# A change to a kernel

A Trainium2 kernel in raw Bass. Each change is traced through the code before it is run; then its result is given, and at the end why.

## The inputs

From the reference program:

~~~python
D_MODEL = 1024
BATCH = 1
SEQ = 512
DEPTH = 1
N_MIXERS = 3
NORM_EPS = 1e-6
RW_HEAD = 64
RW_HEADS = D_MODEL // RW_HEAD
RW_WIDTH = RW_HEADS * RW_HEAD
RW_DECAY_RANK = 64
RW_AAA_RANK = 64
RW_VRES_RANK = 32
RW_GN_EPS = 64e-5
SSD_EXPAND = 2
SSD_WIDTH = SSD_EXPAND * D_MODEL
SSD_HEAD = 64
SSD_HEADS = SSD_WIDTH // SSD_HEAD
SSD_GROUPS = 8
SSD_STATE = 128
SSD_CONV = 4
SSD_CHUNK = 128
SSD_CONV_DIM = SSD_WIDTH + 2 * SSD_GROUPS * SSD_STATE
SB_HEAD = 64
SB_HEADS = D_MODEL // SB_HEAD
SB_WIDTH = SB_HEADS * SB_HEAD
SB_BLOCK = 128
SB_SCALE = 1.0 / math.sqrt(SB_HEAD)
CTX_LEN = 256
GRID_W = 64
F_WIDTH = D_MODEL // 2
F_GROUPS = 4
F_GROUP_DIM = F_WIDTH // F_GROUPS
HEAD_DIM = 64
NA_WIDTH = D_MODEL - F_WIDTH
NA_HEADS = NA_WIDTH // HEAD_DIM
MIX_WIDTH = F_WIDTH + NA_WIDTH
IN_COLS = 2 * F_WIDTH + 4 * NA_WIDTH
WIN_ROWS_MAX = 8
WIN_COLS = 16
EPS = 1e-6
NEG_INF = -1e30
_drawn_inputs = setup_inputs
def setup_inputs(seed=0):
    out = dict(first_inputs(seed))
    for name, value in second_inputs(seed + 1).items():
        if name != "x":
            out[name + "_2"] = value
    return out
def setup_inputs(seed=0):
    import zlib
    import numpy as np
    out = dict(_drawn_inputs(seed))
    spreads = {}
    factors = {'l0_w_up': 5.234,
     'l0_k_k': 3.035,
     'l0_gn_b': 8.0,
     'norm_g_2': 7.303,
     'b_ada_2': 3.648,
     'q_norm_g_2': 8.0,
     'k_norm_g_2': 8.0,
     'rel_bias_2': 46.808}
    for name, (base, spread) in spreads.items():
        noise = np.random.default_rng([zlib.crc32(name.encode()), seed]).standard_normal(out[name].shape)
        drawn = base * np.exp(spread * noise) if base else spread * noise
        out[name] = __import__('jax').numpy.asarray(drawn.astype(out[name].dtype))
    for name, factor in factors.items():
        out[name] = (out[name] * factor).astype(out[name].dtype)
    return out
~~~

## The kernel

This version passes the check below. Parts that the changes do not touch are left out, as marked.

~~~python
import math
from contextlib import ExitStack
import numpy as np
import concourse.bass as bass
from concourse import mybir
T, D, P = 512, 1024, 128
KT, NT = D // P, T // P
PAIRS, HEADS, HD = 8, 16, 64
BLK = 16
LEVELS = 2
CH, NE = 64, T // 64
BATCHES, UNITS = 4, 16
ORDER = [(e, hb) for hb in range(2) for e in range(3)] + [(e, hb) for e in range(3, NE) for hb in range(2)]
GROUPS = len(ORDER)
PLACE = {eh: g for g, eh in enumerate(ORDER)}
DONE_BY = [max(PLACE[e, hb] for e in (2 * j, 2 * j + 1) for hb in range(2)) + 1 for j in range(NT)]
CTX, NAH, GW, GH = 256, 8, 64, 8
# ... lines 18 to 45 left out
        at, w = CONST[name]
# ... lines 47 to 69 left out
    at = np.concatenate([np.arange(GH, GH + 252), np.arange(1, 4), [0]])
# ... lines 71 to 75 left out
def rwkv_then_grid_block(nc, x, vecs, consts, dft_t, near, w_in, w_up, a_up, w_out,
# ... lines 77 to 79 left out
    MUL, ADD, SUB, MAX = ALU.mult, ALU.add, ALU.subtract, ALU.max
    stack = ExitStack()
    with stack:
        def sem(name):
            return stack.enter_context(nc.semaphore(name))
# ... lines 85 to 115 left out
        ident, heads1, gram_mask = con("ident"), con("heads"), con("gram")
# ... lines 117 to 122 left out
        rstd = small(4)
        ssq = small(4)
# ... lines 125 to 129 left out
        MODS = small(48).rearrange("p (c k) -> p c k", k=2)
        GSC = small(16).rearrange("p (c k) -> p c k", k=2)
        CST = small(8)
        MXN = small(32)
        SUMS = small(80)
# ... lines 135 to 142 left out
        KB = roomA.take(4096).rearrange("p (c t) -> p c t", c=KT)
# ... lines 144 to 146 left out
        V_ = roomA.take(4096)
        V = V_.rearrange("p (t n) -> p t n", t=NT)
# ... lines 149 to 154 left out
        XI = [roomA.take(4096).rearrange("p (c t) -> p c t", c=KT) for _ in range(2)]
# ... lines 156 to 161 left out
        WMU = KB[:, 6:8, :].rearrange("p c t -> p (c t)").rearrange("p (k n) -> p k n", k=KT)
# ... lines 163 to 188 left out
        XSG = [ROOT[0].rearrange("p (s c n) -> p s c n", s=2, c=4)] + [XS[:, g % 4] for g in range(1, GROUPS)]
        GMG = [arena[:, at:at + 1024].rearrange("p (h c n) -> p h c n", h=2, c=4) for at in (lts_at, lts_at + 1024)] +\
            [GM[g % 4] for g in range(2, GROUPS)]
# ... lines 192 to 214 left out
        XN = xn_flat.rearrange("p (t n) -> p t n", t=NT)
# ... lines 216 to 223 left out
        XR = arena[:, xr_at:xr_at + 4096].rearrange("p (t n) -> p t n", t=NT)
# ... lines 225 to 238 left out
        X1 = arena[:, b0:b0 + 4096].rearrange("p (t n) -> p t n", t=NT)
# ... lines 240 to 264 left out
        PT = [datt.take(512) for _ in range(4)]
        RGATE = GX[:, 0:512].rearrange("p (c n) -> p c n", c=4)
        RSUM = GX[:, 512:1024]
        FIN = DROOT[1]
        bank_full = [sem(f"bank_full{b}") for b in range(8)]
        bank_free = [sem(f"bank_free{b}") for b in range(8)]
        weights_here = [sem(f"weights_here{s}") for s in range(3)]
        consts_rest = sem("consts_rest")
        consts_here, ups_here, x_again, ctx_here, rel_here, wx_here = [
            sem(n) for n in ("consts_here", "ups_here", "x_again", "ctx_here", "rel_here", "wx_here")]
        x_here = [sem(f"x_here{t}") for t in range(NT)]
# ... lines 276 to 282 stand in the diff
            sem(n) for n in ("csum_ready", "decays_ready", "kmod_ready", "rk_ready", "kappa_ready",
                             "bonus_done")]
        xn_rounded, xn_split, weights_split_d = sem("xn_rounded"), sem("xn_split"), sem("weights_split_d")
        w4_ready, w4n_ready, fo_mixed = sem("w4_ready"), sem("w4n_ready"), sem("fo_mixed")
        mx_rounded, mx_split, mx_split_d, w2_rounded, w2_split = [
            sem(n) for n in ("mx_rounded", "mx_split", "mx_split_d", "w2_rounded", "w2_split")]
        weights_rounded, weights_split, mix_rough, mix_rounded = [
            sem(n) for n in ("weights_rounded", "weights_split", "mix_rough", "mix_rounded")]
        vectors_ready, gate_tanh, c_tanh = [sem(n) for n in ("vectors_ready", "gate_tanh", "c_tanh")]
        y_zeroed, ab_ready, inverted, expanded = [sem(n) for n in ("y_zeroed", "ab_ready", "inverted", "expanded")]
        inv_out = [sem(f"inv_out{b}") for b in range(2)]
        lt_back = [sem(f"lt_back{b}") for b in range(2)]
        lt_out = [sem(f"lt_out{i}") for i in range(2)]
        inv_back = [sem(f"inv_back{b}") for b in range(2)]
        mods_block, pv_done, sums_inverted = sem("mods_block"), sem("pv_done"), sem("sums_inverted")
        sums_spread = sem("sums_spread")
        mods_copied = sem("mods_copied")
        z_ready, y_ready, x_grown, x_added = [[sem(f"{n}{l}") for l in range(LEVELS)] for n in
                                              ("z_ready", "y_ready", "x_grown", "x_added")]
        rhs_ready, values_made, rhs_copied, sa_ready, sa_copied, v_beside, y_made, s_made, s_updated, y_copied = [
            sem(n) for n in ("rhs_ready", "values_made", "rhs_copied", "sa_ready", "sa_copied", "v_beside", "y_made", "s_made",
                             "s_updated", "y_copied")]
        centred, gn_squared, gn_sums, gn_root, y_normed, bv_ready, y_gated = [
            sem(n) for n in ("centred", "gn_squared", "gn_sums", "gn_root", "y_normed", "bv_ready", "y_gated")]
        n2_root, cn_root, cn_ready, xn_ready, mods_ready, pads_ready, gdiag_ready = [
            sem(n) for n in ("n2_root", "cn_root", "cn_ready", "xn_ready", "mods_ready", "pads_ready", "gdiag_ready")]
        qk_squared, qk_done = sem("qk_squared"), sem("qk_done")
        gate2_tanh, bm_ready, masked, out_ready, folded, sines_out = [
            sem(n) for n in ("gate2_tanh", "bm_ready", "masked", "out_ready", "folded", "sines_out")]
        def cols(w, a, n):
            return w.rearrange("(k p) n -> p k n", p=P)[:, :, a:a + n], w.shape[0] // P, n
        stream = [cols(w_in, 4 * D, P)]
        for first in (D, 0):
            stream += [cols(w_in, first + P * b, P) for b in range(KT)]
        stream += [cols(w_in, 2 * D + 256 * b, 256) for b in range(4)]
        split_g = len(stream)
        stream += [cols(w_in, 3 * D + P * b, P) for b in range(KT)]
# ... lines 320 to 333 left out
        class Steps:
            def __init__(self, eng, s):
                self.eng, self.s, self.n = eng, s, 0
            def did(self, ins):
                ins.then_inc(self.s, 1)
                self.n += 1
            def wait(self):
                self.eng.wait_ge(self.s, self.n)
            def own(self, ins):
                self.did(ins)
                self.wait()
# ... lines 345 to 352 left out
        def stored(eng, key):
            b, n = where[key]
            eng.wait_ge(bank_free[b], n)
# ... lines 356 to 363 left out
        PU = NT * NAH // 2
# ... lines 365 to 375 left out
        MODS_BY = {g: {} for g in range(-1, GROUPS + 5)}
# ... lines 377 to 381 left out
        def _(pe):
# ... lines 383 to 389 left out
            def out_bank(key, b):
                if uses[b]:
                    pe.wait_ge(bank_free[b], uses[b])
                uses[b] += 1
                where[key] = (b, uses[b])
                return banks[b]
            turn = [0]
            def next_bank(key, n=6):
                turn[0] = (turn[0] + 1) % n
                return out_bank(key, turn[0])
            def full(ins, key):
                ins.then_inc(bank_full[where[key][0]], 1)
                block_key[taken[0] - 1] = key
# ... lines 403 to 406 left out
                    pe.wait_ge(weights_split_d, SPLIT_D.index(taken[0]) + 1)
                weights()
                i = (taken[0] - 1) % 3
                return WLO[i], WHI[i]
            def split_product(o, w_lo, w_hi, x_lo, x_hi, k):
                wk = slice(k * P, (k + 1) * P)
                mm(o[:, :], w_hi[:, wk], x_hi, start=(k == 0), stop=False)
                mm(o[:, :], w_hi[:, wk], x_lo, start=False, stop=False)
                return mm(o[:, :], w_lo[:, wk], x_hi, start=False, stop=(k == KT - 1))
            def accumulate(o, lhs, rhs, n=KT):
                for k in range(n):
# ... lines 418 to 435 stand in the diff
            full(last, "low")
            pe.wait_ge(consts_rest, 16)
            def turn_norm(c):
                pe.wait_ge(k_spread, c + 1)
                o = out_bank(("kn", c), 6)
                for t in range(NT):
                    last = nc.tensor.transpose(o[:, t * P:(t + 1) * P], KNORM[c][:, t * P:(t + 1) * P], ident)
                full(last, ("kn", c))
            for m, name in ((2, "k"), (3, "r")):
                for c in range(KT):
                    lo, hi = split_weights()
                    o = next_bank((name, c))
# ... lines 448 to 451 left out
                    full(last, (name, c))
                    if m == 3:
                        pe.wait_ge(k_squared, c + 1)
                        o = next_bank(("kss", c))
                        for t in range(NT):
# ... lines 457 to 464 left out
            bonus_bank = out_bank("bonus", 7)
            def bonus(c):
# ... lines 467 to 473 left out
                else:
                    full(last, "bonus")
            def first_l(c):
                pe.wait_ge(ab_ready, c + 1)
                o = [next_bank(("lt", c, h)) for h in range(2)]
                for j in range(NT):
                    at = slice(j * P, (j + 1) * P)
                    for h in range(2):
                        last = mm(o[h][:, at], AB[side[h], c, at], AR[side[h], 0, c, at], start=True, stop=True,
                                  skip_group_check=True)
                        if j == NT - 1:
                            last.then_inc(bank_full[where["lt", c, h][0]], 1)
            for c in range(KT):
                o = [next_bank((name, c)) for name in ("w", "a")]
# ... lines 488 to 494 left out
                o = next_bank(("v", b, h))
                for i in range(2):
                    t = 2 * h + i
                    last = accumulate(o[:, i * 256:(i + 1) * 256], lambda k: XI[0][:, k, t * P:(t + 1) * P],
# ... lines 499 to 501 left out
                full(last, ("v", b, h))
# ... lines 503 to 508 left out
            def gram(g):
                e, hb = ORDER[g]
                at = slice(e * CH, (e + 1) * CH)
                o = [out_bank(("gram", g, h), 4 + h) for h in range(2)]
                for i in range(4):
                    c = 4 * hb + i
                    for s in range(2):
                        for h in range(2):
                            src = (AB, KB)[s]
                            last = mm(o[h][side[h ^ s ^ 1], i * P:(i + 1) * P], src[side[h], c, at], AR[side[h], :, c, at],
                                      start=True, stop=True, skip_group_check=True)
                            if i == 3 and s == 1:
                                last.then_inc(bank_full[4 + h], 1)
            def turned(g):
                e, hb = ORDER[g]
                at = slice(e * CH, (e + 1) * CH)
                o = [out_bank(("turn", g, h), 4 + h) for h in range(2)]
                for i in range(4):
                    for s in range(2):
                        for h in range(2):
                            src = (AB, KB)[s]
                            last = mm(o[h][side[h ^ s ^ 1], i * CH:(i + 1) * CH], src[side[h], 4 * hb + i, at],
                                      ident[side[h], side[h]], start=True, stop=True, skip_group_check=True)
                            if i == 3 and s == 1:
                                last.then_inc(bank_full[4 + h], 1)
# ... lines 534 to 566 left out
            def rhs_values(g, i):
                e, hb = ORDER[g]
                if i == 0:
                    pe.wait_ge(rhs_copied, g) if g else stored(pe, ("g", 6))
                    pe.wait_ge(x_added[0], min(g + 2, GROUPS))
# ... lines 572 to 590 left out
            def scan_sa(g):
# ... lines 592 to 595 left out
                if g:
                    pe.wait_ge(s_updated, min(g, GROUPS - 2))
# ... lines 598 to 630 left out
            def modulation(n):
                w = weights()
                if n == 0:
                    out_bank("mods", MODS_BANK)
# ... lines 635 to 649 left out
            def turn_y(j, piece):
# ... lines 651 to 654 left out
                name, src = ("yT", YT[j]) if piece % 2 == 0 else ("bT", V[:, j, :])
                o = out_bank((name, j, h), 3 if j < 2 else ((3, 0, 1, 2), (1, 2, 7, 4))[j - 2][piece])
                ov = o.rearrange("p (a k e t) -> p a k e t", a=2, k=2, e=2)
                for a in range(2):
                    for e in range(2):
                        first = (h * 512 + e * 256 if src is YT[j] else e * 512 + h * 256) + a * P
                        last = nc.tensor.transpose(ov[:, a, :, e, :], src[:, first:first + P], ident)
                last.then_inc(bank_full[where[name, j, h][0]], 1)
            def mods_here(g, k):
                n = MODS_BY[g].get(k)
                if n is None:
# ... lines 666 to 670 left out
            for c in range(KT):
                lo, hi = split_weights()
                o = next_bank(("g", c)) if c < 6 else out_bank(("g", c), (6, 1)[c - 6])
# ... lines 674 to 677 left out
                full(last, ("g", c))
                if c == 5:
                    pe.wait_ge(kappa_ready, KT)
                if c in (5, 6):
                    gram(c - 5)
# ... lines 683 to 687 left out
            def project_y(t, h, i):
# ... lines 689 to 693 left out
                if i == 0:
                    out_bank(("o", t, h), OUT_BANKS[t, h]) if (t, h) in OUT_BANKS else next_bank(("o", t, h))
# ... lines 696 to 701 left out
            for g in range(-1, GROUPS + 2):
                now, nxt, old = 0 <= g < GROUPS, g + 1 < GROUPS, 0 < g <= GROUPS
                if nxt:
                    off_product(g + 1, 0)
                elif old:
                    for i in range(4):
                        rhs_values(g - 1, i)
                if now:
                    off_product(g, 1)
                if g == GROUPS + 1:
                    project_y(0, 1, 0)
                if 0 <= g - 2 < GROUPS:
                    scan_out(g - 2)
                if old and (not now or follows(g - 1)):
                    for i in range(4):
# ... lines 717 to 733 stand in the diff
                    turn_y((g - 1) // 4 - 2, (g - 1) % 4)
            def turn_x1(t):
                pe.wait_ge(xn_ready, t + 1)
                for h in range(2):
                    o = next_bank(("xT", t, h))
                    for i in range(4):
                        last = nc.tensor.transpose(o[:, i * P:(i + 1) * P], XN[:, t, (4 * h + i) * P:(4 * h + i + 1) * P],
                                                   ident)
                    last.then_inc(bank_full[where["xT", t, h][0]], 1)
            for piece in range(4):
                turn_y(2, piece)
# ... lines 745 to 753 left out
            for h in range(4):
                o = next_bank(("cT", h))
                for i in range(2):
                    for t in range(2):
                        c = 2 * h + i
                        last = nc.tensor.transpose(o[:, i * 256 + t * P:i * 256 + (t + 1) * P],
                                                   CX[:, t, c * P:(c + 1) * P], ident)
                last.then_inc(bank_full[where["cT", h][0]], 1)
            items = []
            def head_norm(i):
                n = CTX if ITEMS[i][0] == "ck" else T
                pe.wait_ge(qk_squared, i + 1)
                o = next_bank(("ss", i))
                mm(o[:, 0:n], heads1, DTMP[i % 2][:, 0:n], start=True, stop=True)\
                    .then_inc(bank_full[where["ss", i][0]], 1)
            def xn_output(name, c):
                lo, hi = split_weights()
                o = next_bank((name, c))
# ... lines 772 to 775 left out
                full(last, (name, c))
            def qk_output(name, c, w, h):
                if name == "ck":
                    o = next_bank((name, c))
                    full(accumulate(o[:, 0:CTX], lambda k: w[:, k, h * P:(h + 1) * P], lambda k: CNT[:, k, :]),
# ... lines 781 to 801 left out
            for t in range(NT):
# ... lines 803 to 805 left out
            def project_v(nb):
                w = weights()
                for b3 in range(3):
                    o = next_bank(("vv", nb, b3))
# ... lines 810 to 819 left out
                    full(last, ("vv", nb, b3))
# ... lines 821 to 936 left out
            for n in range(4):
# ... lines 938 to 947 left out
                full(last, ("fo", n))
            for h in range(2):
                pe.wait_ge(gdiag_ready, h + 1)
                o = next_bank(("gx", h))
                full_ins = mm(o[:, :], con("ones"), GDIAG[h], start=True, stop=True)
                full_ins.then_inc(bank_full[where["gx", h][0]], 1)
            def mixed_rows(oi, nb, slot, at, ks, first):
                for k in ks:
                    wk = slice(k * 256, (k + 1) * 256)
                    mm(oi, MXHI[k][:, at], W2HI[nb][:, wk], start=(first and k == 4), stop=False, skip_group_check=True)
                    mm(oi, MXHI[k][:, at], W2LO[slot][:, wk], start=False, stop=False, skip_group_check=True)
                    last = mm(oi, MXLO[k][:, at], W2HI[nb][:, wk], start=False, stop=(k == 3), skip_group_check=True)
# ... lines 960 to 964 left out
            first_z = [next_bank(("z", 0, th)) for th in range(2)]
            for ks in ((4, 5, 6, 7), (0, 1, 2, 3)):
                for th in range(2):
                    for i in range(2):
                        at = slice((2 * th + i) * P, (2 * th + i + 1) * P)
# ... lines 970 to 972 left out
                    if ks[0] == 0:
                        full(last, ("z", 0, th))
            for nb in range(1, 4):
# ... lines 976 to 978 left out
                for th in range(2):
                    o = next_bank(("z", nb, th))
                    for i in range(2):
                        at = slice((2 * th + i) * P, (2 * th + i + 1) * P)
                        last = mixed_rows(o[:, i * 256:(i + 1) * 256], nb, slot, at, (4, 5, 6, 7, 0, 1, 2, 3), True)
                    full(last, ("z", nb, th))
        @block.sync
        def _(sp):
# ... lines 987 to 996 left out
            for t in range(NT):
                sp.dma_start(V[:, t, :], x_t[:, t, :]).then_inc(x_here[t], 16)
            for n, (src, k, w) in enumerate(stream):
# ... lines 1000 to 1013 left out
                if n == 43:
                    sp.wait_ge(y_made, GROUPS)
# ... lines 1016 to 1025 left out
                sp.wait_ge(out_ready, i + 1)
                sp.dma_start(out.rearrange("(t p) n -> p t n", p=P)[:, 2 * th:2 * th + 2, 256 * nb:256 * nb + 256],
                             OUTB[i % 4]).then_inc(out_stored[i % 4], 16)
            for s in out_stored:
                sp.wait_ge(s, 32)
        @block.scalar
        def _(act):
            A = nc.scalar.activation
            own = Steps(act, act_steps)
            eps, gn_eps, eps64 = [con("eps")[:, i:i + 1] for i in range(3)]
            first = CONST["eps"][0] + CONST["eps"][1]
            act.dma_start(CON[:, 0:first], consts[:, 0:first]).then_inc(consts_here, 16)
# ... lines 1038 to 1056 stand in the diff
                free(A(HT[:, c, 1:T + 1], o[:, :], ACT.Copy, scale=vec("norm", c)), ("hT", c))
            def round_weights(i):
                n = (SPLIT_A + SPLIT_D)[i]
                act.wait_ge(weights_here[n % 3], 16 * (n // 3 + 1))
                A(WHI[n % 3][:, :], WR[n % 3][:, 0:1024], ACT.Copy).then_inc(weights_rounded, 1)
# ... lines 1062 to 1074 stand in the diff
            own.did(A(LOW[side[0], :], o[side[0], :], ACT.Tanh))
            free(A(LOW[side[1], :], o[side[1], :], ACT.Copy), "low")
            for c in range(KT):
                round_weights(c + 2)
                free(A(KB[:, c, :], arrived(act, ("k", c))[:, :], ACT.Copy), ("k", c))
                round_mix(3, c)
            def square_k(c):
                act.wait_ge(k_scaled, c + 1)
                if c >= 2:
                    arrived(act, ("kss", c - 2))
                A(SQ2[c % 2], AR[:, 0, c, :], ACT.Square).then_inc(k_squared, 1)
            def spread_norm(c):
# ... lines 1087 to 1089 left out
                A(KNORM[c].rearrange("p (t n) -> p t n", n=HD), KINV[c % 2].unsqueeze(2).broadcast_to([P, 2 * NT, HD]), ACT.Copy)\
                    .then_inc(k_spread, 1)
            square_k(0)
            for c in range(KT):
# ... lines 1094 to 1099 left out
                free(A(AR[:, 1, c, :], arrived(act, ("r", c))[:, :], ACT.Copy), ("r", c))
                free(A(KINV[c % 2], arrived(act, ("kss", c))[:, 0:2 * NT], ACT.Sqrt), ("kss", c))
            spread_norm(KT - 1)
            def copy_l(c):
                for h in range(2):
# ... lines 1105 to 1108 left out
                    free(A(LTS[h], o[:, :], ACT.Copy), ("lt", c, h))
                    stored(act, ("lt", c, h))
                    dst = bass.AP(lt_dram.tensor, at * NT * P * (P + 1), [[P, P], [P * (P + 1), NT], [1, P]])
                    act.dma_start(dst, LTS[h].rearrange("p (j t) -> p j t", j=NT)).then_inc(lt_out[h], 16)
# ... lines 1113 to 1121 left out
            for c in range(KT):
# ... lines 1123 to 1125 left out
                free(A(SIGW, o[:, :], ACT.Tanh, scale=0.5, bias=half_vec("w0", c)), ("w", c))
                free(A(AB[:, c, :], arrived(act, ("a", c))[:, :], ACT.Tanh, scale=0.5, bias=half_vec("a0", c)), ("a", c))
# ... lines 1128 to 1130 left out
                A(KMOD, AB[:, c, :], ACT.Identity, bias=NKA[:, c:c + 1], scale=HKA[:, c:c + 1]).then_inc(kmod_ready, 1)
                act.wait_ge(csum_ready, c + 1)
                csum = CSUM.rearrange("p (e t) -> p e t", e=NE)
                A(E1[:, :, 1:CH + 1], csum, ACT.Exp, scale=-KAPPA)
                A(E2, CSUM, ACT.Exp, scale=KAPPA)
                A(E1[:, :, 0], MID[:, 0:NE], ACT.Exp, scale=KAPPA)
                A(MID[:, NE:2 * NE], MID[:, 0:NE], ACT.Exp, scale=-KAPPA).then_inc(decays_ready, 1)
# ... lines 1138 to 1140 left out
                for s in range(2):
                    ins = A(vh.rearrange("p (i s) n -> p i s n", s=2)[:, :, s, :],
                            o[side[s], :].rearrange("p (i n) -> p i n", i=2), ACT.Copy)
                free(ins, ("v", b, h))
                round_mix(5, c)
# ... lines 1146 to 1152 left out
            def take_gate(c):
# ... lines 1154 to 1156 left out
                A(SQ2[c % 2], o[:, :], ACT.Tanh, scale=0.5).then_inc(gate_tanh, 1)
# ... lines 1158 to 1167 left out
            def copy_turned(g):
                for h in range(2):
                    o = arrived(act, ("turn", g, h))
                    free(A(BK[:, g % 3, h], o[:, 0:256].rearrange("p (c n) -> p c n", c=4), ACT.Copy), ("turn", g, h))
            def copy_rhs(g):
                act.wait_ge(rhs_ready, g + 1)
                A(RH, rhs_out, ACT.Copy).then_inc(rhs_copied, 1)
            def copy_sa(g):
                act.wait_ge(sa_ready, g + 1)
                for h in range(2):
                    A(SAV[side[1 - h], g % 2, :, h, :], sa_out[side[1 - h]], ACT.Copy).then_inc(sa_copied, 1)
            def copy_y(g):
# ... lines 1180 to 1182 left out
                A(YT[e // 2][:, at:at + 256].rearrange("p (c n) -> p c n", c=4), y_out, ACT.Copy).then_inc(y_copied, 1)
            def copy_mods(g, k):
                n = MODS_BY[g].get(k, 12)
                if n < 12:
                    act.wait_ge(mods_block, n + 1)
                    A(MROW, banks[MODS_BANK][:, 0:256], ACT.Copy).then_inc(mods_copied, 1)
            def square_y(j):
# ... lines 1190 to 1192 left out
                A(SQ, YT[j], ACT.Square).then_inc(gn_squared, 1)
            def root_y(j):
                act.wait_ge(gn_sums, j + 1)
                A(GST[:, 128 + 16 * j:144 + 16 * j], GST[:, 64 + 16 * j:80 + 16 * j], ACT.Sqrt, bias=gn_eps,
                  scale=1.0 / HD).then_inc(gn_root, 1)
            def take_y(j, h):
                o = arrived(act, ("yT", j, h))
                for i in range(4):
                    c = 4 * h + i
                    ins = A(YG[j][:, c, :], o[:, i * P:(i + 1) * P], ACT.Identity, bias=vec("gn_b", c),
                            scale=vec("gn_w", c))
                free(ins, ("yT", j, h))
            for g in range(-1, GROUPS + 2):
                nxt, old = g + 1 < GROUPS, 0 < g <= GROUPS
                if old and not follows(g - 1):
                    copy_rhs(g - 1)
                if 0 <= g - 2 < GROUPS:
# ... lines 1210 to 1220 stand in the diff
                    take_y((g - 1) // 4 - 2, (g - 1) % 4 // 2)
                j = (g - 1) // 4 - 1
                if 6 <= g < GROUPS and g % 4 == 2:
                    square_y(j)
                if 7 <= g < GROUPS and g % 4 == 3:
                    root_y(j)
            square_y(3)
            take_y(2, 0)
            root_y(3)
            take_y(2, 1)
            act.wait_ge(ctx_here, 16)
            for t in range(2):
                own.own(A(CNJ, CX[:, t, :], ACT.Square, accum_out=SUMS[:, t:t + 1]))
            A(SUMS[:, 2:4], SUMS[:, 0:2], ACT.Sqrt, bias=eps, scale=1.0 / D).then_inc(cn_root, 1)
            def square_x1(t):
                for h in range(2):
                    stored(act, ("o", t, h))
                own.own(A(XN[:, t, :], X1[:, t, :], ACT.Square, accum_out=ssq[:, t:t + 1]))
                A(rstd[:, t:t + 1], ssq[:, t:t + 1], ACT.Sqrt, bias=eps, scale=1.0 / D).then_inc(n2_root, 1)
            def take_x1(t):
                for h in range(2):
                    o = arrived(act, ("xT", t, h))
                    for i in range(4):
                        c = 4 * h + i
                        dst = XNP[:, c, HD:HD + T].rearrange("p (col r) -> p r col", r=GH)[:, 2 * t:2 * t + 2, :]
                        ins = A(dst, o[:, i * P:(i + 1) * P].rearrange("p (r col) -> p r col", r=2), ACT.Identity,
                                bias=MODS[:, c, 0:1], scale=GSC[:, c, 0:1])
# ... lines 1248 to 1253 left out
            for h in range(4):
                o = arrived(act, ("cT", h))
                for i in range(2):
                    c = 2 * h + i
                    ins = A(CNT[:, c, :], o[:, i * 256:(i + 1) * 256], ACT.Identity, bias=MODS[:, c, 1:2],
                            scale=GSC[:, c, 1:2])
# ... lines 1260 to 1264 left out
            def root(i):
# ... lines 1266 to 1270 left out
                free(A(DROOT[i % 2][:, 0:n], o[:, 0:n], ACT.Sqrt, bias=eps64 if q else eps,
                       scale=1.0 if q else 1.0 / HD), ("ss", i))
            def take_v(nb):
                at = slice(nb * 256, (nb + 1) * 256)
                for b3 in range(3):
                    o = arrived(act, ("vv", nb, b3)).rearrange("p (i n) -> p i n", i=2)
                    if b3 < 2:
                        t = V_TILES[2 * b3]
                        ins = A(VP[:, t:V_TILES[2 * b3 + 1] + 1:b3 + 1, at], o, ACT.Copy)
                    else:
                        A(VP[:, 6, at], o[:, 0, :], ACT.Copy)
                        for h, t in ((0, 4), (1, 0)):
                            ins = A(VP[side[h], t, at], o[side[h], 1, :], ACT.Copy)
                    free(ins, ("vv", nb, b3))
            def round_xn():
                stored(act, ("xT", 3, 1))
                for c in range(KT):
                    A(XNHI[c][:, :], XNP[:, c, HD:HD + T], ACT.Copy).then_inc(xn_rounded, 1)
            for i, key in enumerate(ITEMS):
# ... lines 1290 to 1302 left out
                A(DTMP[i % 2][:, 0:n], o[:, 0:n], ACT.Square).then_inc(qk_squared, 1)
# ... lines 1304 to 1307 left out
            def take_beside(i):
                name, c = BESIDE[i]
                o = arrived(act, (name, c))
                if name == "f":
                    if c:
                        act.wait_ge(folded, c)
                    free(A(FIN, o[:, :], ACT.Copy), (name, c))
                else:
                    A(GATE[:, c, :], o[:, :], ACT.Tanh, scale=0.5).then_inc(gate2_tanh, 1)
            for p in range(PU + 1):
# ... lines 1318 to 1321 left out
                for n in (2 * p, 2 * p + 1):
                    act.wait_ge(masked, n + 1)
                    nm = MXN2[:, n % 4:n % 4 + 1]
                    A(PB[n % 4][:, 0:WIN], PB[n % 4][:, 0:WIN], ACT.Exp, bias=nm, accum_out=SUMS[:, 8 + n:9 + n])
                    free(A(PB[n % 4][:, WIN:512], banks[where["s", n][0]][:, WIN:512], ACT.Exp, bias=nm,
                           accum_out=SUMS[:, 40 + n:41 + n]), ("s", n))
                for i in beside_at(p + 2, begins):
                    round_weights(len(SPLIT_A) + 8 + i)
            def round_mx(c):
                A(MXHI[c][:, :], MIX[:, c, :], ACT.Copy).then_inc(mx_rounded, 1)
            def round_w2(i):
                n = len(stream) - 4 + i
                act.wait_ge(weights_here[n % 3], 16 * (n // 3 + 1))
                A(W2HI[i][:, :], WR[n % 3], ACT.Copy).then_inc(w2_rounded, 1)
            for t in range(2):
                o = arrived(act, ("uc", 0, t))[:, 0:4 * (HD + 1)].rearrange("p (g k) -> p g k", k=HD + 1)
                A(UC[:, 0, t, :].rearrange("p (g k) -> p g k", k=HD), o[:, :, 0:HD], ACT.Copy)
                free(A(UCN[:, t, :], o[:, :, HD], ACT.Copy), ("uc", 0, t))
                free(A(UC[:, 1, t, :], arrived(act, ("uc", 1, t))[:, 0:4 * HD], ACT.Copy), ("uc", 1, t))
            o = arrived(act, "uc256")[0:1, 0:4 * (HD + 1)].rearrange("p (g k) -> p g k", k=HD + 1)
            A(UCS[:, 0:4 * HD].rearrange("p (g k) -> p g k", k=HD), o[:, :, 0:HD], ACT.Copy)
            free(A(UCS[:, 4 * HD:4 * HD + 4], o[:, :, HD], ACT.Copy), "uc256")
            n = len(stream) - 6
            act.wait_ge(weights_here[n % 3], 16 * (n // 3 + 1))
            A(W4N, WR[n % 3][HD:HD + 4, 2 * T:3 * T], ACT.Copy).then_inc(w4n_ready, 1)
            round_w2(0)
            free(A(YW[:, 0, :], arrived(act, ("yf", 0))[:, :], ACT.Copy), ("yf", 0))
            free(A(YN, arrived(act, ("yf", 2))[HD:HD + 4, 0:T // 2 + 1], ACT.Copy), ("yf", 2))
            free(A(YW[:, 1, :], arrived(act, ("yf", 1))[:, :], ACT.Copy), ("yf", 1))
# ... lines 1351 to 1353 left out
            def copy_sines(c):
                A(SINES[:, c, 1:T // 2], arrived(act, ("fo", c))[:, T // 2 + 1:T], ACT.Copy).then_inc(sines_out, 1)
# ... lines 1356 to 1359 left out
                act.wait_ge(fo_mixed, c + 1)
                round_mx(c)
                if c == 1:
                    round_w2(1)
            round_w2(2)
            arrived(act, ("z", 0, 1))
            round_w2(3)
        @block.vector
        def _(dve):
            TT, TS, STT = nc.vector.tensor_tensor, nc.vector.tensor_scalar, nc.vector.scalar_tensor_tensor
            own = Steps(dve, dve_steps)
# ... lines 1371 to 1391 stand in the diff
            def split_mix(m, c):
# ... lines 1393 to 1407 stand in the diff
            own.did(TT(SILC[:, :, 0:2].rearrange("p c k -> p k c"), SILT[:, 16:32].rearrange("p (k c) -> p k c", k=2),
                       VECS[:, VEC["c"]:VEC["c"] + 16].rearrange("p (k c) -> p k c", k=2), MUL))
            for c in range(KT):
                mix(3, c)
            for c in range(KT):
                split_mix(3, c)
                stored(dve, ("k", c))
                TS(AR[:, 0, c, :], KB[:, c, :], vec("k_k", c), None, MUL).then_inc(k_scaled, 1)
            arrived(dve, ("k", 7))
            for c in range(KT):
                mix(4, c)
            def norm_k(c):
                free(TT(AR[:, 0, c, :], AR[:, 0, c, :], arrived(dve, ("kn", c))[:, :], MUL), ("kn", c))
            for c in range(KT):
                stored(dve, ("kss", c))
                own.own(TS(KINV[c % 2], KINV[c % 2], 1e-12, None, MAX))
                nc.vector.reciprocal(KINV[c % 2], KINV[c % 2]).then_inc(k_inverse, 1)
                mix(5, c)
                if c:
                    norm_k(c - 1)
            def gate(cc):
                dve.wait_ge(gate_tanh, cc + 1)
                free(STT(GT[:, cc, :], SQ2[cc % 2], 1.0, arrived(dve, ("g", cc))[:, :], ADD, MUL), ("g", cc))
            PARTS = [(1, 5), (5, 8), (8, 11), (11, 13), (13, 15), (15, 16)]
            def solve(b, part):
                xo = XO[b][:, :, 0]
                if part == 0:
                    own.own(nc.vector.memset(xo, 0.0))
                    own.did(nc.vector.memset(xo.rearrange("p q a b -> p q (a b)")[:, :, 0:BLK * BLK:BLK + 1], 1.0))
                    dve.wait_ge(lt_back[b], 32)
                    own.wait()
                for i in range(*PARTS[part]):
# ... lines 1440 to 1442 left out
                    own.own(nc.vector.tensor_reduce(xo[:, :, i, 0:i], tmp, AX.X, ADD))
                if part == 5:
                    nc.vector.tensor_copy(XO[b][:, :, 1], xo.rearrange("p q a b -> p q b a")).then_inc(inverted, 1)
            for c in range(KT):
# ... lines 1447 to 1449 left out
                own.own(TS(SIGW, SIGW, 0.5, 0.5, MUL, ADD))
                csum = CSUM.rearrange("p (e t) -> p e t", e=NE)
                own.own(nc.vector.tensor_tensor_scan(CSUM, con("reset"), SIGW, 0.0, MUL, ADD))
# ... lines 1453 to 1458 left out
                own.did(STT(AB[:, c, :], AB[:, c, :], 1.0, AR[:, 0, c, :], ADD, MUL))
# ... lines 1460 to 1465 left out
                own.did(STT(AB[:, c, :], AB[:, c, :], 0.5, E2, MUL, MUL))
                a8 = AR[:, 0, c, :].rearrange("p (e t) -> p e t", e=NE)
                STT(a8, a8, -1.0, E1[:, :, 0:CH], MUL, MUL).then_inc(ab_ready, 1)
                own.did(TT(F[:, c, 0:NE - 1], E1[:, 0:NE - 1, CH], MID[:, NE + 1:2 * NE], MUL))
                r8 = AR[:, 1, c, :].rearrange("p (e t) -> p e t", e=NE)
                own.did(TT(r8, r8, E1[:, :, 1:CH + 1], MUL))
# ... lines 1472 to 1474 left out
                split_mix(5, c)
            arrived(dve, ("v", 3, 1))
            def mask_gram(g, h):
                o = arrived(dve, ("gram", g, h)).rearrange("p (c n) -> p c n", c=4)
                free(TT(GMG[g][:, h], o, gram_mask.unsqueeze(1).broadcast_to([P, 4, 2 * CH]), MUL), ("gram", g, h))
# ... lines 1480 to 1491 left out
            for i in range(2):
                for h in range(2):
                    mask_gram(i, h)
# ... lines 1495 to 1502 left out
            def add_x(g, l):
                dve.wait_ge(x_grown[l], g + 1)
                b = BLK << l
                for w in range(0 if l < LEVELS - 1 else 1, 2):
                    x = halves2(XSG[g][:, w], b, w)
                    ins = TT(x, x, corners[l][w].rearrange("p c (m b) -> p c m b", b=b), ADD)
                ins.then_inc(x_added[l], 1)
            def update(g):
# ... lines 1511 to 1518 left out
                else:
                    own.own(TT(STMP, s_out, st, ADD))
# ... lines 1521 to 1523 left out
            def centre(j):
                dve.wait_ge(y_copied, DONE_BY[j])
                own.own(nc.vector.tensor_reduce(stat(0, j), heads_of(YT[j]), AX.X, ADD))
                own.own(TS(stat(0, j), stat(0, j), 1.0 / HD, None, MUL))
                TT(heads_of(YT[j]), heads_of(YT[j]), bc(stat(0, j)), SUB).then_inc(centred, 1)
            def finish_y(j, h):
# ... lines 1530 to 1532 left out
                free(TT(y, y, o.rearrange("p (c n) -> p c n", c=4), ADD), ("bT", j, h))
                stored(dve, ("bT", j, h))
                STT(y, y, 0.5, GT[:, 4 * h:4 * h + 4, j * P:(j + 1) * P], MUL, MUL).then_inc(y_gated, 1)
            def take_mods():
                o = arrived(dve, "mods")
                b2 = VECS[:, VEC["b_shift"]:VEC["b_shift"] + 24].unsqueeze(2).broadcast_to([P, 24, 2])
                free(TT(MODS, o[:, 256:304].rearrange("p (c k) -> p c k", k=2), b2, ADD), "mods")
                stored(dve, "mods")
                own.own(TS(GSC, MODS[:, 8:16, :], 1.0, None, ADD))
# ... lines 1542 to 1546 left out
            def sum_y(j):
                dve.wait_ge(gn_squared, j + 1)
                nc.vector.tensor_reduce(stat(1, j), heads_of(SQ), AX.X, ADD).then_inc(gn_sums, 1)
            def norm_y(j):
                dve.wait_ge(gn_root, j + 1)
                own.own(nc.vector.reciprocal(stat(2, j), stat(2, j)))
                TT(heads_of(YT[j]), heads_of(YT[j]), bc(stat(2, j)), MUL).then_inc(y_normed, 1)
            for g in range(-1, GROUPS + 1):
                now, nxt, old = 0 <= g < GROUPS, g + 1 < GROUPS, 0 < g <= GROUPS
                if nxt:
                    mask_z(g + 1, 0)
                if now:
# ... lines 1559 to 1571 stand in the diff
                if 8 <= g <= GROUPS and g % 4 == 0:
                    norm_y(j)
                if 9 <= g < 17 and g % 2 == 0:
                    finish_y((g - 1) // 4 - 2, (g - 1) % 4 // 2)
                if 6 <= g < GROUPS and g % 4 == 2:
                    centre(j)
                if 7 <= g < GROUPS and g % 4 == 3:
                    sum_y(j)
            centre(3)
            finish_y(2, 0)
            sum_y(3)
# ... lines 1583 to 1585 left out
            def make_x1(t, h):
                at = slice(512 * h, 512 * h + 512)
                free(TT(X1[:, t, at], arrived(dve, ("o", t, h))[:, :], XR[:, t, at], ADD), ("o", t, h))
# ... lines 1589 to 1595 left out
            own.own(nc.vector.reciprocal(SUMS[:, 2:4], SUMS[:, 2:4]))
            for t in range(2):
                TS(CX[:, t, :], CX[:, t, :], SUMS[:, 2 + t:3 + t], None, MUL).then_inc(cn_ready, 1)
            def norm_x1(t):
                dve.wait_ge(n2_root, t + 1)
                own.own(nc.vector.reciprocal(rstd[:, t:t + 1], rstd[:, t:t + 1]))
                TS(XN[:, t, :], X1[:, t, :], rstd[:, t:t + 1], None, MUL).then_inc(xn_ready, 1)
# ... lines 1603 to 1611 left out
            def scale_heads(i):
# ... lines 1613 to 1615 left out
                own.own(nc.vector.reciprocal(r, r))
# ... lines 1617 to 1623 left out
            for i, key in enumerate(ITEMS):
# ... lines 1625 to 1636 left out
                free(TS(head_dst(i), arrived(dve, key)[:, 0:n], g, None, MUL), key)
# ... lines 1638 to 1640 left out
            def gate_beside(i):
                c = BESIDE[i][1]
                dve.wait_ge(gate2_tanh, i + 1)
                free(STT(GATE[:, c, :], GATE[:, c, :], 1.0, arrived(dve, ("g2", c))[:, :], ADD, MUL), ("g2", c))
            def fold(i):
# ... lines 1646 to 1648 left out
                for at, first, last in ((0, GH, GH + 251), (252, 1, 3)):
# ... lines 1650 to 1652 left out
                    TT(UE[:, c, at:at + n], a, b, ADD)
# ... lines 1654 to 1656 left out
            def spread_waves(c):
# ... lines 1658 to 1660 left out
                own.did(TT(FO[:, c, 1:T // 2], a, b, ADD))
                own.did(TT(turned_round(FO[:, c, T // 2 + 1:T]), a, b, SUB))
                free(nc.vector.tensor_copy(FO[:, c, 0:T // 2 + 1:T // 2], o[:, 0:T // 2 + 1:T // 2]), ("fo", c))
                own.wait()
                stored(dve, ("fo", c))
            def mask_scores(n):
# ... lines 1667 to 1678 left out
                TS(MXN2[:, n % 4:n % 4 + 1], m2, -1.0, None, MUL).then_inc(masked, 1)
# ... lines 1680 to 1688 left out
            def invert_sums(qt):
# ... lines 1690 to 1692 left out
                nc.vector.reciprocal(s1, s1).then_inc(sums_inverted, 1)
# ... lines 1694 to 1737 left out
            TT(w4[:, 0:2, :], w4[:, 0:2, :], w4[:, 2:4, :], ADD).then_inc(w4_ready, 1)
# ... lines 1739 to 1765 left out
        def _(pool):
            TT, TS = nc.gpsimd.tensor_tensor, nc.gpsimd.tensor_scalar
# ... lines 1768 to 1773 left out
            pool.wait_ge(consts_here, 32)
            pool.wait_ge(weights_here[0], 16)
            for m in range(2):
                at = slice(64 * m, 64 * m + 64)
                mu = VECS[:, VEC["mu_" + "wa"[m]]:VEC["mu_" + "wa"[m]] + KT].unsqueeze(2).broadcast_to([P, KT, 64])
                TT(WMU[:, :, at], block_view(0)[:, :, at], mu, MUL).then_inc(low_scaled, 1)
# ... lines 1780 to 1797 left out
            def values_beside(g):
# ... lines 1799 to 1801 left out
                pool.wait_ge(expanded, min(g + 3, GROUPS))
# ... lines 1803 to 1835 left out
            for v in range(3):
                for h in range(NAH):
                    r = REL[:, h * RBW:h * RBW + 1]
                    bias = bass.AP(r.tensor, r.offset + 7 * 31, [list(r.ap[0]), [1, 32], [-31, GH]])
# ... lines 1840 to 1861 left out
            for i in range(8):
# ... lines 1863 to 1867 left out
                TT(OUTB[i % 4], OUTB[i % 4], X1[:, 2 * th:2 * th + 2, at], ADD).then_inc(out_ready, 1)
# ... lines 1869 to 1911 left out
~~~

## The check

Each version is built for the chip and then run in the instruction-level simulator with its race detector on. The run must end, and the outputs must be finite and agree with the reference within bounds. A version can fail by a data race, a semaphore race, a deadlock, NaN or inf, wrong values, a read of memory that it has not written, or a refusal by the build. The simulator fills memory that was never written with NaN and refuses most reads of bytes that still belong to an earlier tile. The race detector takes semaphore waits and drains, with what follows from them, as order. Queue order serves between TensorE's matmuls and transposes, except in the row-tile case below; on another engine it does not order a compute instruction's write after an earlier compute instruction's read, whatever the distance. It also counts as data races, when nothing orders them, two engines on one PSUM bank and 32-partition quadrant, reads included; two matmuls from different row tiles of one tiling mode into one bank and quadrant; and two Pool instructions in which different Q7 cores both read or both write the same 16 partitions, the cores being counted from each operand's start partition. A wait on an engine's compute instruction covers its earlier compute instructions. Most reads of SBUF or PSUM bytes last written under another tensor's name are refused, padding included.

## Change 1, to the kernel above

~~~diff
--- before.py
+++ after.py
@@ -276,7 +276,7 @@
         out_stored = [sem(f"out_stored{i}") for i in range(4)]
         act_steps, dve_steps, pool_steps = sem("act_steps"), sem("dve_steps"), sem("pool_steps")
         k_inverse, k_spread = sem("k_inverse"), sem("k_spread")
-        x_summed, x_rooted, dx_ready, low_scaled = [sem(n) for n in ("x_summed", "x_rooted", "dx_ready", "low_scaled")]
+        x_rooted, dx_ready, low_scaled = [sem(n) for n in ("x_rooted", "dx_ready", "low_scaled")]
         x_squared, x_scaled, mixed = sem("x_squared"), sem("x_scaled"), sem("mixed")
         k_scaled, k_squared = sem("k_scaled"), sem("k_squared")
         csum_ready, decays_ready, kmod_ready, rk_ready, kappa_ready, bonus_done = [
@@ -418,18 +418,25 @@
                     last = mm(o, lhs(k), rhs(k), start=(k == 0), stop=(k == n - 1))
                 return last
             pe.wait_ge(consts_here, 32)
-            pe.wait_ge(x_scaled, NT)
-            for c in range(KT):
-                o = next_bank(("hT", c))
-                for t in range(NT):
-                    last = nc.tensor.transpose(o[:, t * P:(t + 1) * P], V[:, t, c * P:(c + 1) * P], ident)
-                full(last, ("hT", c))
+            turned_h = [out_bank(("hT", c), (c + 1) % 8) for c in range(KT)]
+            for t in range(NT):
+                pe.wait_ge(x_scaled, t + 1)
+                for c in range(KT):
+                    if t == NT - 1 and c == KT // 2:
+                        pe.wait_ge(x_scaled, NT + 1)
+                    last = nc.tensor.transpose(turned_h[c][:, t * P:(t + 1) * P], V[:, t, c * P:(c + 1) * P], ident)
+                    if t == NT - 1:
+                        full(last, ("hT", c))
             w = weights()
             o = next_bank("low")
-            pe.wait_ge(low_scaled, 2)
             for k in range(KT):
-                pe.wait_ge(dx_ready, k + 1)
                 for wk, x in ((w, HT[:, k, 1:T + 1]), (WMU, DX[:, k, :])):
+                    if wk is w:
+                        stored(pe, ("hT", k))
+                    else:
+                        pe.wait_ge(dx_ready, k + 1)
+                    if wk is WMU and k == 0:
+                        pe.wait_ge(low_scaled, 2)
                     for m in range(2):
                         last = mm(o[side[m], :], wk[:, k, 64 * m:64 * m + 64], x, start=(k == 0 and wk is w),
                                   stop=(k == KT - 1 and wk is WMU), skip_group_check=True)
@@ -717,17 +724,17 @@
                         from_state(g - 1, i)
                 if g in (GROUPS - 1, GROUPS):
                     project_y(0, 0, g - GROUPS + 1)
-                if nxt:
-                    turned(g + 1)
+                if 0 <= g < GROUPS - 2:
+                    gram(g + 2)
                 mods_here(g, 0)
                 if nxt:
                     grow(g + 1, 0)
                 if now:
                     grow(g, 1)
-                if 0 <= g < GROUPS - 2:
-                    gram(g + 2)
                 if old:
                     scan_sa(g - 1)
+                if nxt:
+                    turned(g + 1)
                 mods_here(g, 1)
                 mods_here(g, 2)
                 if 9 <= g < 17:
@@ -1038,19 +1045,14 @@
             act.dma_start(VECS, vecs).then_inc(consts_here, 16)
             act.wait_ge(dve_steps, 1)
             A(CST[:, 7:8], CST[:, 6:7], ACT.Sqrt)
-            for t in (0, 2):
+            for t in range(NT):
                 act.wait_ge(x_here[t], 16)
-                own.did(A(XI[0][:, 2 * t:2 * t + 2, :], V[:, t, :].rearrange("p (a b) -> p a b", a=2), ACT.Square,
+                own.own(A(XI[0][:, 2 * t:2 * t + 2, :], V[:, t, :].rearrange("p (a b) -> p a b", a=2), ACT.Square,
                           accum_out=ssq[:, t:t + 1]))
+                if t == 0:
+                    act.wait_ge(consts_here, 32)
+                A(rstd[:, t:t + 1], ssq[:, t:t + 1], ACT.Sqrt, bias=eps, scale=1.0 / D).then_inc(x_squared, 1)
             act.dma_start(CON[:, first:], consts[:, first:]).then_inc(consts_rest, 16)
-            act.wait_ge(consts_here, 32)
-            act.wait_ge(x_summed, 2)
-            own.wait()
-            A(rstd, ssq, ACT.Sqrt, bias=eps, scale=1.0 / D).then_inc(x_squared, 1)
-            act.wait_ge(x_rooted, 1)
-            for t in (2, 3):
-                act.wait_ge(x_here[t], 16)
-                A(V[:, t, :], V[:, t, :], ACT.Copy, scale=rstd[:, t:t + 1]).then_inc(x_scaled, 1)
             act.wait_ge(vectors_ready, 1)
             def copy_h(c):
                 o = arrived(act, ("hT", c))
@@ -1062,13 +1064,13 @@
             def round_mix(m, c):
                 act.wait_ge(mix_rough, KT * nth_split[m] + c + 1)
                 A(XHI[m][c][:, :], MIXES[m][:, c, :], ACT.Copy).then_inc(mix_rounded, 1)
-            for c in range(KT + 2):
+            for c in range(KT + 3):
                 if c < KT:
                     copy_h(c)
                 if c == 3:
                     round_weights(0)
-                if c >= 2:
-                    round_mix(2, c - 2)
+                if c >= 3:
+                    round_mix(2, c - 3)
             round_weights(1)
             o = arrived(act, "low")
             A(SILT[:, 0:16], VECS[:, VEC["c"]:VEC["c"] + 16], ACT.Tanh, scale=0.5).then_inc(c_tanh, 1)
@@ -1210,11 +1212,11 @@
                     copy_y(g - 2)
                 if old and follows(g - 1):
                     copy_rhs(g - 1)
-                if nxt:
-                    copy_turned(g + 1)
                 copy_mods(g, 0)
                 if old:
                     copy_sa(g - 1)
+                if nxt:
+                    copy_turned(g + 1)
                 copy_mods(g, 1)
                 copy_mods(g, 2)
                 if 9 <= g < 17 and g % 2 == 1:
@@ -1371,21 +1373,18 @@
             own.did(nc.vector.memset(CST, 0.0))
             own.did(nc.vector.memset(SILC, 0.0))
             own.did(nc.vector.memset(HT[:, :, 0:1], 0.0))
-            for t in (1, 3):
-                dve.wait_ge(x_here[t], 16)
-                x2 = V[:, t, :].rearrange("p (a b) -> p a b", a=2)
-                nc.vector.tensor_tensor_reduce(out=XI[1][:, 2 * t:2 * t + 2, :], in0=x2, in1=x2, scale=1.0, scalar=0.0,
-                                               op0=MUL, op1=ADD, accum_out=ssq[:, t:t + 1]).then_inc(x_summed, 1)
             dve.wait_ge(consts_here, 32)
             own.did(TS(HVEC, VECS[:, VEC["w0"]:VEC["w0"] + 2 * KT], 0.5, None, MUL))
             own.did(TS(HKA, VECS[:, VEC["k_a"]:VEC["k_a"] + KT], 0.5, None, MUL))
             TS(NKA, VECS[:, VEC["k_a"]:VEC["k_a"] + KT], -0.5, 1.0, MUL, ADD).then_inc(vectors_ready, 1)
-            dve.wait_ge(x_squared, 1)
-            nc.vector.reciprocal(rstd, rstd).then_inc(x_rooted, 1)
-            dve.wait_ge(x_rooted, 1)
-            for t in (0, 1):
-                dve.wait_ge(x_here[t], 16)
-                TS(V[:, t, :], V[:, t, :], rstd[:, t:t + 1], None, MUL).then_inc(x_scaled, 1)
+            for t in range(NT):
+                dve.wait_ge(x_squared, t + 1)
+                r = rstd[:, t:t + 1]
+                nc.vector.reciprocal(r, r).then_inc(x_rooted, 1)
+                dve.wait_ge(x_rooted, t + 1)
+                for h in range(1 + t // (NT - 1)):
+                    at = slice(0, D) if t < NT - 1 else slice(512 * h, 512 * h + 512)
+                    TS(V[:, t, at], V[:, t, at], r, None, MUL).then_inc(x_scaled, 1)
             def mix(m, c):
                 ins = STT(MIXES[m][:, c, :], DX[:, c, :], vec("mu_" + "wakrvg"[m], c), HT[:, c, 1:T + 1], MUL, ADD)
                 ins.then_inc(mix_rough if m in XHI else mixed, 1)
@@ -1393,15 +1392,15 @@
                 dve.wait_ge(mix_rounded, KT * nth_split[m] + c + 1)
                 TT(XLO[m][c][:, :], MIXES[m][:, c, :], XHI[m][c][:, :].bitcast(f32), SUB).then_inc(mixed, 1)
             own.wait()
-            for c in range(KT + 2):
+            for c in range(KT + 3):
                 if c < KT:
                     stored(dve, ("hT", c))
                     TT(DX[:, c, :], HT[:, c, 0:T], HT[:, c, 1:T + 1], SUB).then_inc(dx_ready, 1)
-                if 1 <= c <= KT:
-                    dve.wait_ge(dx_ready, c)
-                    mix(2, c - 1)
-                if c >= 2:
-                    split_mix(2, c - 2)
+                if 2 <= c < KT + 2:
+                    dve.wait_ge(dx_ready, c - 1)
+                    mix(2, c - 2)
+                if c >= 3:
+                    split_mix(2, c - 3)
             dve.wait_ge(consts_rest, 16)
             dve.wait_ge(c_tanh, 1)
             own.own(TS(SILT[:, 16:32], SILT[:, 0:16], 0.5, 0.5, MUL, ADD))
@@ -1559,13 +1558,13 @@
                     mask_z(g, 1)
                 if 0 <= g - 2 < GROUPS:
                     update(g - 2)
+                if 0 <= g < GROUPS - 2:
+                    for h in range(2):
+                        mask_gram(g + 2, h)
                 if nxt:
                     add_x(g + 1, 0)
                 if now:
                     add_x(g, 1)
-                if 0 <= g < GROUPS - 2:
-                    for h in range(2):
-                        mask_gram(g + 2, h)
                 if g == 8:
                     take_mods()
                 j = (g - 1) // 4 - 1
~~~

### Trace

1. The hunks, in order.
   - Semaphores: `x_summed` goes.
   - PE head: the eight `hT` transposes move to banks `(c + 1) % 8` by `out_bank`, with `t` outer. The `low` product waits per `k` on `stored(pe, ("hT", k))` and `dx_ready`, and at `k == 0` on `low_scaled`.
   - PE loop: `gram(g + 2)` moves ahead of `grow`, and `turned(g + 1)` moves after `scan_sa(g - 1)`. Both use banks 4 and 5.
   - ACT head: four squares into `XI[0]` with `ssq`, and one `Sqrt` per `t` with `x_squared`. ACT no longer scales `V`.
   - ACT mix loop: `KT + 3` trips, `round_mix(2, c - 3)`.
   - ACT loop: `copy_turned` goes after `copy_sa`.
   - DVE head: the square reductions go. There is one reciprocal and scale per `t`, with `x_scaled` reaching 5.
   - DVE mix loop: `mix(2, c - 2)`, `split_mix(2, c - 3)`.
   - DVE loop: `mask_gram` goes before both `add_x`.

2. Does a wait on `x_summed` survive? Its two increments and the printed `act.wait_ge(x_summed, 2)` are all removed. No printed line names it any more.

3. ACT head. For each t, ACT waits `x_here[t]`, squares into `XI[0][:, 2t:2t+2, :]` (slices 0-1, 2-3, 4-5, 6-7 of 8) and waits on its own step. It then reads `ssq[:, t:t+1]`. `eps` lies in `CON`, and the wait `consts_here, 32` comes before the first such `Sqrt`. The rest of `CON` is still loaded by the same line, later, and PE still waits `consts_rest` after `low`.

4. DVE head. It no longer waits `x_here[t]`. Is its read of `V[:, t]` ordered after the DMA? `x_squared >= t+1` comes from an ACT instruction issued after ACT's wait on `x_here[t]` and after the wait for the square's completion. That also orders the square's read of `V` before DVE's in-place write. The reciprocal on `rstd[:, t:t+1]` is followed by `x_rooted >= t+1` before its use as scalar. The Trainium skill's Vector page warns of a stale scalar without such a wait, and this wait closes it. ACT writes a different `rstd` column meanwhile.

5. Counts of `x_scaled`. `range(1 + t // 3)` gives 1, 1, 1, 2, a total of 5. PE waits 1, 2, 3, 4, and at t=3, c=4 waits 5. Columns 0:512 serve c=0..3, and the second half serves c=4..7. Counts and halves agree.

6. Transposes. Bank order is 1..7, 0, each with `uses` 0 before, so there is no wait. Each bank receives four 128-column pieces, 512 fp32, exactly 2 KiB. The t order interleaves banks. By the Trainium skill's PSUM page a clear of `has_written` leaves data intact, and transposes accumulate nothing, so the earlier pieces stay. `full` increments only at t=3, after all four pieces in PE order. `full` writes `block_key[taken[0] - 1]` with the same `taken` as before.

7. `low` takes `next_bank`, with turn now 1: bank 1, waiting for `hT` 0 to be freed. For each k the `w` product reads `HT[:, k, 1:T + 1]`, written by `copy_h(k)`, whose completion is `bank_free`. `stored` waits for it. `DX` has `dx_ready >= k+1`. `WMU` at k=0 waits `low_scaled` 2. The pool only reads the weight block that `w` also reads. The start flag still falls on the first product of each half.

8. The mix loops. DVE trip 0: DX0. Trip 2: DX2, `dx_ready >= 1`, mix 0. Trip 3: DX3, mix 1, split 0, which waits rounding 0. ACT trip 3: `copy_h(3)`, weights, then rounding 0, which waits mix 0 from DVE trip 2. DVE trip 2 needs only `hT` 2. Trip 7: DX7, mix 5, split 4. Trip 9: mix 7, split 6. Trip 10: split 7. ACT rounds 0..7 in trips 3..10. Each wait points to an earlier trip or an earlier line, so no cycle forms.

9. Bank rotation. The eight `hT` no longer advance `turn`, so later `next_bank` calls shift by two. Counting the printed calls gives `g` 0..5 in banks 0..5 (formerly 2, 3, 4, 5, 0, 1), if no other call is hidden. Then `gram(0)` in banks 4 and 5 waits for `g` 4 and 5 to be freed by `gate`. Would DVE reach `mask_gram(0, 0)` before `gate(5)`? The gate calls stand in lines left out, so this stays open. Data safety does not suffer: `out_bank` waits follow the new placement, and freeing `g` 5 on DVE covers the earlier gates.

10. Banks 6 and 7 now have one earlier use. `("kn", 0)` and `bonus` go through `out_bank` and wait for `copy_h(5)` and `copy_h(6)`, long done.

11. Main loop, banks 4 and 5. Trip -1: `turned(0)` waits for `gram(1)`'s mask. Trip 0: `gram(2)` waits `copy_turned(0)` (ACT trip -1), and `turned(1)` waits `mask_gram(2)` (DVE trip 0). A middle trip 8: `gram(10)` waits `copy_turned(8)` of trip 7, then `scan_sa(7)`, then `turned(9)` waits `mask_gram(10)`. Trip 14: no gram, `turned(15)` waits `copy_turned(14)` of trip 13. ACT's order of `copy_rhs`, `copy_sa`, `copy_turned` matches PE's. DVE's `update(g - 2)` needs `scan_out(g - 2)`, earlier on PE. No cycle appears.

12. Could `mask_gram(g + 2)` overwrite `GM[(g - 2) % 4]` too soon? Its reader `scan_out(g - 2)` precedes `gram(g + 2)` on PE, and DVE waits for that gram. The Trainium skill's TensorE page has matmuls complete in program order. The overwrite is ordered.

13. `BK[(g + 1) % 3]` is slot (g - 2) % 3. `scan_out(g - 2)` precedes `turned(g + 1)`, which ACT awaits. The copy itself lands three trips before `scan_out(g + 1)`, and the later reuse of banks 4 and 5 or `copy_sa` on ACT follows it.

14. Lost coverage: `turned` used to stand before `grow` and brought DVE's previous trip with it. Does `grow(g + 1, 0)` now overwrite a corner that `add_x(g, 0)` is reading? `grow` reads what `mask_z(g + 1, 0)` produces, with semaphore `y_ready`. `mask_z` is issued after the previous trip's `add_x`. The wait itself is in omitted lines, but that product is new data each trip. `scan_sa` runs at trip GROUPS with neither gram nor turned near it, so its `rhs_copied` order cannot have hung on them.

15. Weighing. The printed head and loop orders close. The riskiest new access is PE's split read of `V` at t=3, closed by `pe.wait_ge(x_scaled, NT + 1)`. The remaining risk is a deadlock from the shifted bank rotation against unseen gate or output order. The forecast is a pass.

Verdict before the run: it passes the check (chance of passing: 80 in 100).

### Result

The version passed the check.

## Why change 1 passed

A near version deadlocked:

~~~text
DeadlockException: Deadlock detected!
simulate(): machine quiescent with 41 timeline(s) still parked — deadlock:
  core 0 I-147: parked on SemWait { wait: SyncWait { sync_type: semaphore, id: 109, ant_name: Some("bank_free1"), wait_mode: sem_ge_imm, wait_value: Some(1), wait_reg: None }, receive_overhead_ns: 12 }
  core 0 I-5872: parked on SemWait { wait: SyncWait { sync_type: semaphore, id: 103, ant_name: Some("bank_full3"), wait_mode: sem_ge_imm, wait_value: Some(2), wait_reg: None }, receive_overhead_ns: 0 }
[cut]
~~~

From that version to this one:

~~~diff
--- before.py
+++ after.py
@@ -419,5 +419,5 @@
                 return last
             pe.wait_ge(consts_here, 32)
-            turned_h = [next_bank(("hT", c)) for c in range(KT)]
+            turned_h = [out_bank(("hT", c), (c + 1) % 8) for c in range(KT)]
             for t in range(NT):
                 pe.wait_ge(x_scaled, t + 1)
~~~

The risky place is the head of the tensor queue. Eight `hT` banks are now claimed before the first transpose, and each bank is marked full only at `t == NT - 1`. `out_bank` waits on `bank_free` whenever `uses[b]` is nonzero, so all eight claims must fall on unused banks. `out_bank(("hT", c), (c + 1) % 8)` gives 1, 2, 3, 4, 5, 6, 7, 0: eight different banks, no wait.

The near version claimed them with `next_bank`, whose default `n=6` gives 1, 2, 3, 4, 5, 0, 1, 2. The seventh claim, `hT` 6, meets bank 1 with `uses` 1 and emits a wait for `bank_free1` at 1. That increment comes from `copy_h(0)`, which needs bank 1 full, and its transposes stand after the wait. The message shows this: I-147 is parked on `bank_free1`, wait value 1. The message does not say what I-5872, on `bank_full3` at 2, belongs to; likely it is stranded behind the same stop.

Before the change, each bank was claimed, filled and marked full before the next claim, so reuse of bank 1 could be served. The deciding rule comes from the code: a claim that waits for a release must not precede the work that leads to that release.

On a chip. No chip run of this version is shown, and a pass in the simulator leaves that open.

The trace in hindsight. The forecast was right. Step 6 decided it: banks 1 to 7 and then 0, each with no earlier use, so no claim waits before the transposes. It did not spell out that six rotating banks would stop at the seventh claim. The recount of 65 rotating calls before `g` 0 confirms banks 0 to 5 in step 9. That step left the unseen gate order open, and step 14 rested on left-out waits around `grow`; the clean run settles both for the simulator. Step 15 named the split read of `V` as the riskiest access, while the near failure lay in the bank claims.

To carry over. When a loop is turned so that several PSUM banks are claimed before any is filled, count the claims against the rotation length and check that no claim waits for a release that depends on work issued after it.
